# Two-layer four-branch recurrent sequence mixer with gated merge and RMS norms

A Trainium2 kernel in Tile, and a series of changes to it. Each change is traced through the code, then its result is given.

Each of two layers normalises and transposes x into hn, then streams weight units through proj_T and proj_N, where every product is three float32r matmuls on hi and lo halves. PE writes the projections into four pm banks. The consume callbacks evacuate them on ScalarE and VectorE into SBUF tiles of the tags "h" and "tm" and into sm. The four branches are generators that pump advances by credit after each consume and drain finishes. They use four px banks, and merge adds their gated outputs into md. Semaphores derived from tile accesses order the engines, and a tile takes its slot at its first write, in code order within a tag.

## The inputs

The reference program's inputs, by name, type and shape:

~~~text
x: float32 [1, 512, 1024]
norm_g: float32 [2, 1024]
w_in: float32 [2, 1024, 10768]
a_conv_w: float32 [2, 4, 512]
a_conv_b: float32 [2, 512]
a_gate_a_w: float32 [2, 8, 64, 64]
a_gate_a_b: float32 [2, 512]
a_gate_x_w: float32 [2, 8, 64, 64]
a_gate_x_b: float32 [2, 512]
a_lambda: float32 [2, 512]
b_conv_w: float32 [2, 4, 1024]
b_conv_b: float32 [2, 1024]
b_dt_bias: float32 [2, 8]
b_a_log: float32 [2, 8]
b_d_skip: float32 [2, 8]
b_norm_g: float32 [2, 512]
c_i_bias: float32 [2, 4]
c_f_bias: float32 [2, 4]
c_norm_g: float32 [2, 512]
d_norm_g: float32 [2, 512]
w_branch: float32 [2, 4, 512, 1024]
w_out: float32 [2, 1024, 1024]
final_norm_g: float32 [1024]
~~~

## The kernel

This version passes the check below.

~~~python
import math
from contextlib import ExitStack
import concourse.bass as bass
import concourse.tile as tile
from concourse import mybir
from concourse._compat import with_exitstack
F32 = mybir.dt.float32
F32R = mybir.dt.float32r
AF = mybir.ActivationFunctionType
ALU = mybir.AluOpType
AX = mybir.AxisListType
L = 2
S = 512
D = 1024
P = 128
NT = S // P
W = 512
EPS = 1e-6
KT = D // P
OFF = {}
_o = 0
for _n, _w in (("ax", 512), ("az", 512), ("xbc", 1024), ("bz", 512), ("dt", 8),
               ("cq", 512), ("ck", 512), ("cv", 512), ("co", 512), ("cz", 512),
               ("ci", 4), ("cf", 4), ("dq", 256), ("dk", 256), ("dv", 512),
               ("dz", 512), ("g", 4096)):
    OFF[_n] = _o
    _o += _w
BLOCKS = (
    [("cv", 1)]
    + [("ax", b) for b in range(2)]
    + [("xbc", b) for b in range(4)]
    + [("bz", b) for b in range(2)]
    + [("cq", b) for b in range(2)]
    + [("ck", b) for b in range(2)]
    + [("az", b) for b in range(2)]
)
def plan():
    u = []
    def proj(name, b, w=256):
        for h in range(2):
            u.append(("in", OFF[name] + 256 * b, h))
    def merge(n):
        for b in range(4):
            proj("g", 4 * n + b)
            u.append(("br", n, 256 * b))
    def two(*names):
        for name in names:
            for b in range(2):
                proj(name, b)
    for name, b in BLOCKS:
        proj(name, b)
    merge(0)
    merge(1)
    proj("dq", 0)
    proj("dk", 0)
    two("dv", "co", "cz", "dz")
    merge(2)
    merge(3)
    for b in range(4):
        for h in range(2):
            u.append(("out", 256 * b, h))
    return u
PLAN = plan()
NU = len(PLAN)
WARM = 13
C_ID, C_TRI, C_MID, C_NEG, C_DE, C_CD, C_KD, C_N = (
    0, 128, 256, 384, 512, 516, 518, 522)
D_DM, D_DS, D_COS, D_SIN, D_N = 0, 512, 768, 1024, 1280
(G_NORM, G_ACW, G_ACB, G_ABA, G_ABX, G_LAM, G_BCW, G_BCB, G_BN, G_CN, G_DN, G_N) = (
    0, 8, 24, 28, 32, 36, 40, 72, 80, 84, 88, 92)
@with_exitstack
def body(ctx, tc, x_in, wu, wz, ag, pp, br, fg, cst, cstd, out, xs, rows):
    nc = tc.nc
    mm, V, A, G = nc.tensor.matmul, nc.vector, nc.scalar, nc.gpsimd
    cp = ctx.enter_context(tc.tile_pool(name="cp", bufs=1))
    lp = ctx.enter_context(tc.tile_pool(name="lp", bufs=1))
    wp = ctx.enter_context(tc.tile_pool(name="wp", bufs=1))
    hp = ctx.enter_context(tc.tile_pool(name="hp", bufs=1))
    sp = ctx.enter_context(tc.tile_pool(name="sp", bufs=1))
    pm = ctx.enter_context(tc.tile_pool(name="pm", bufs=4, space=bass.MemoryType.PSUM))
    px = ctx.enter_context(tc.tile_pool(name="px", bufs=8 - 4, space=bass.MemoryType.PSUM))
    NH = 36
    NTR = 10
    NTM = 5
    uid = [0]
    def nm(s):
        uid[0] += 1
        return f"{s}_{uid[0]}"
    def heap(name, shape=(P, 512), dt=F32):
        return hp.tile(list(shape), dt, name=nm(name), tag="h", bufs=NH)
    def tran(name, shape=(P, 512), dt=F32):
        return hp.tile(list(shape), dt, name=nm(name), tag="t", bufs=NTR)
    def tmain(name, shape=(P, 512), dt=F32):
        return hp.tile(list(shape), dt, name=nm(name), tag="tm", bufs=NTM)
    def small(name, shape, bufs=2):
        return sp.tile(list(shape), F32, name=nm(name), tag=name, bufs=bufs)
    def psm(shape=(P, 512)):
        return pm.tile(list(shape), F32, name=nm("pm"), tag="pm")
    def psx(shape=(P, 512)):
        return px.tile(list(shape), F32, name=nm("px"), tag="px")
    def bc(ap, n):
        return ap.unsqueeze(len(ap.shape)).to_broadcast(list(ap.shape) + [n])
    def bc1(ap, n):
        sh = list(ap.shape)
        return ap.unsqueeze(1).to_broadcast([sh[0], n] + sh[1:])
    c = cp.tile([P, C_N], F32, name="cst_sb")
    ident = c[:, C_ID:C_ID + P]
    tri = c[:, C_TRI:C_TRI + P]
    mid = c[:, C_MID:C_MID + P]
    neg = c[:, C_NEG:C_NEG + P]
    prm = [cp.tile([P, G_N], F32, name=f"pp{l}") for l in range(L)]
    brd = [cp.tile([P, 32], F32, name=f"br{l}") for l in range(L)]
    xt = {}
    def load(dst, src):
        tc.keep_in_program_order(nc.sync.dma_start(dst, src))
    def load_x(src, t, h):
        xt[t, h] = heap("x")
        load(xt[t, h], src[t * P:(t + 1) * P, h * 512:(h + 1) * 512])
    ones = cp.tile([P, P], F32, name="ones")
    mhalf = cp.tile([P, 4], F32, name="mhalf")
    phalf = cp.tile([P, 1], F32, name="phalf")
    ptiny = cp.tile([P, 1], F32, name="ptiny")
    pscale = cp.tile([P, 1], F32, name="pscale")
    cd = cp.tile([P, D_N], F32, name="cstd_sb")
    sD = cp.tile([P, 2, 2, P], F32, name="sD")
    with tc.high_priority():
        load_x(x_in, 0, 0)
        load(ident, cst[:, C_ID:C_ID + P])
        load_x(x_in, 0, 1)
        load(prm[0], pp[0])
        V.memset(ones, 1.0)
        G.memset(mhalf, -0.5)
        warm = psx([P, P])
        for _ in range(WARM):
            mm(warm, ones, ones, start=True, stop=True)
    def late_loads():
        load(brd[0], br[0:1, :].to_broadcast([P, 32]))
        load(c[:, P:], cst[:, P:])
        load(cd, cstd)
        for l in range(1, L):
            load(prm[l], pp[l])
            load(brd[l], br[l:l + 1, :].to_broadcast([P, 32]))
        G.memset(sD, 0.0)
        G.memset(phalf, 0.5)
        G.memset(ptiny, 1e-17)
        G.memset(pscale, 20.0 * math.log(2.0))
    class Stream:
        def __init__(self):
            self.nxt = 0
            self.ready = {}
        def load(self):
            i = self.nxt
            self.nxt += 1
            l, r = divmod(i, NU + 2)
            with tc.high_priority():
                if r < 2:
                    n = 4 * 272
                    src = wz[l, r]
                else:
                    n = 1024
                    src = wu[l * NU + r - 2]
                raw = wp.tile([P, n], F32, name=nm("wr"), tag="wr", bufs=3)
                load(raw, src)
                hi = wp.tile([P, n], F32R, name=nm("wh"), tag="wh", bufs=4)
                lo = wp.tile([P, n], F32R, name=nm("wl"), tag="wl", bufs=4)
                A.copy(hi, raw)
                V.tensor_tensor(lo, raw, hi.bitcast(F32), ALU.subtract)
            self.ready[i] = (hi, lo)
        def get(self, i):
            while self.nxt < min(i + 5, L * (NU + 2)):
                self.load()
            return self.ready.pop(i)
    ws = Stream()
    upos = [0]
    def take(n):
        r = [ws.get(upos[0] + j) for j in range(n)]
        upos[0] += n
        return r
    jobs = []
    credit = [0.0]
    def pump(us):
        credit[0] = min(credit[0] + us, 6.0)
        while jobs and credit[0] > 0:
            try:
                credit[0] -= next(jobs[0][0]) / jobs[0][1]
            except StopIteration:
                jobs.pop(0)
    def drain(job):
        while any(j[0] is job for j in jobs):
            for _ in jobs[0][0]:
                pass
            jobs.pop(0)
    def start(job, rate):
        jobs.append((job, rate))
        return job
    def mm3(ps, lh, ll, rh, rl, first, last):
        mm(ps, lh, rh, start=first, stop=False)
        mm(ps, lh, rl, start=False, stop=False)
        mm(ps, ll, rh, start=False, stop=last)
    def proj_T(acts, consume, nu=2):
        us = take(nu)
        for ct in range(2):
            ps = psm()
            n = 4 * nu
            for j in range(n):
                hi, lo = us[j // 4]
                o = (j % 4) * 256 + ct * P
                mm3(ps, hi[:, o:o + P], lo[:, o:o + P], acts[j][0], acts[j][1],
                    j == 0, j == n - 1)
            consume(ct, ps)
            pump(0.65 * n)
    def proj_N(acts, consume, w=256):
        us = take(2)
        for t in range(NT):
            ps = psm()
            for j in range(8):
                hi, lo = us[j // 4]
                o = (j % 4) * w
                s = slice(t * P, (t + 1) * P)
                mm3(ps[:, :w], acts[j][0][:, s], acts[j][1][:, s],
                    hi[:, o:o + w], lo[:, o:o + w], j == 0, j == 7)
            consume(t, ps)
            pump(2.6)
    def split(hi, lo, src, scale):
        A.activation(hi, src, AF.Copy, scale=scale)
        V.scalar_tensor_tensor(lo, src, scale, hi.bitcast(F32), ALU.mult, ALU.subtract)
    def pair(name):
        return heap(name + "h", dt=F32R), heap(name + "l", dt=F32R)
    def rsqrt(dst, src, mul, n):
        V.tensor_scalar(dst, src, mul, EPS, ALU.mult, ALU.add)
        G.tensor_tensor(dst, dst, mhalf[:, :n], ALU.pow)
    def transpose4(src, w=P):
        ps = psx()
        for j in range(4):
            nc.tensor.transpose(ps[:, j * P:(j + 1) * P], src[:, j * P:(j + 1) * P], ident)
        return ps
    def softplus(dst, v, shape):
        m = small("spm", shape)
        e = small("spe", shape)
        w2 = small("spw", shape)
        V.scalar_tensor_tensor(m, v, -1.0, v, ALU.mult, ALU.max)
        A.activation(e, m, AF.Exp, scale=-1.0)
        V.tensor_scalar(m, e, 2.0, None, ALU.add)
        V.reciprocal(m, m)
        V.tensor_tensor(e, e, m, ALU.mult)
        V.tensor_tensor(w2, e, e, ALU.mult)
        V.tensor_scalar(m, w2, 1.0 / 17, None, ALU.mult)
        for k in (15, 13, 11, 9, 7, 5, 3):
            V.scalar_tensor_tensor(m, m, 1.0 / k, w2, ALU.add, ALU.mult)
        V.scalar_tensor_tensor(m, m, 1.0, e, ALU.add, ALU.mult)
        V.tensor_scalar(e, v, 0.0, None, ALU.max)
        V.scalar_tensor_tensor(dst, m, 2.0, e, ALU.mult, ALU.add)
    def gate2(dst, z):
        A.activation(dst, z, AF.Tanh, scale=0.5)
        V.scalar_tensor_tensor(dst, dst, 1.0, z, ALU.add, ALU.mult)
    ssq = {}
    def square_sum(l, t, col, ap):
        junk = tran("sq")
        A.activation(junk[:, :ap.shape[1]], ap, AF.Square, accum_out=ssq[l][:, t, col:col + 1])
    def partial_sum(l, t):
        v = small("xp", [P, 1], 4)
        V.tensor_reduce(v, ssq[l][:, t, 0:3], AX.X, ALU.add)
        V.tensor_scalar(v, v, 1.0 / D, EPS, ALU.mult, ALU.add)
        return v
    def rstd_of(l, t, part):
        r = small("xr", [P, 1], 4)
        V.tensor_scalar(r, ssq[l][:, t, 3:4], 1.0 / D, part, ALU.mult, ALU.add)
        G.tensor_tensor(r, r, mhalf[:, :1], ALU.pow)
        return r
    def norm_scale(l, t, part):
        r = rstd_of(l, t, part)
        xn = [tmain("xn") for _ in range(2)]
        if l == 0:
            dg = small("dg", [P, P], 2)
            V.tensor_scalar(dg, ident, r, None, ALU.mult)
            return xn, [xt[t, h] for h in range(2)], dg
        for h in range(2):
            V.tensor_scalar(xn[h], xt[t, h], r, None, ALU.mult)
        return xn, xn, None
    def norm_turn(l, t, xs_, hn):
        xn, src, dg = xs_
        for h in range(2):
            ps = psx()
            for j in range(4):
                s = slice(j * P, (j + 1) * P)
                if dg is None:
                    nc.tensor.transpose(ps[:, s], src[h][:, s], ident)
                else:
                    mm(ps[:, s], src[h][:, s], dg, start=True, stop=True)
            o = (slice(None), slice(4 * h, 4 * h + 4), slice(t * P, (t + 1) * P))
            g = prm[l][:, G_NORM + 4 * h:G_NORM + 4 * h + 4]
            V.tensor_tensor(xn[h].rearrange("p (k s) -> p k s", k=4),
                            ps.rearrange("p (k s) -> p k s", k=4), bc(g, P), ALU.mult)
            v = xn[h].rearrange("p (k s) -> p k s", k=4)
            A.copy(hn[0][o], v)
            V.tensor_tensor(hn[1][o], v, hn[0].bitcast(F32)[o], ALU.subtract)
    def new_hn():
        return [hp.tile([P, KT, S], F32R, name=nm("hn"), tag=f"hn{j}", bufs=1) for j in range(2)]
    def load_gates(l):
        r = []
        for j in range(2):
            t = tran("agw")
            nc.scalar.dma_start(t, ag[l, :, 512 * j:512 * j + 512])
            r.append([hp.tile([P, 512], F32R, name=nm("ag"), tag="ag", bufs=4) for _ in range(2)])
            A.copy(r[j][0], t)
            V.tensor_tensor(r[j][1], t, r[j][0].bitcast(F32), ALU.subtract)
        return r
    def conv(ps, p, cw, cb):
        acc = heap("cv")
        A.activation(acc, ps, AF.Identity, scale=p[:, cw + 3:cw + 4], bias=p[:, cb:cb + 1])
        for k in range(1, 4):
            V.scalar_tensor_tensor(acc[:, k:], ps[:, :S - k], p[:, cw + 3 - k:cw + 4 - k],
                                   acc[:, k:], ALU.mult, ALU.add)
        return acc
    def branch_a(l, xcs, agt, ksp, km2):
        p = prm[l]
        rs, es, xs_ = [], [], []
        for ct in range(4):
            xh, xl = tran("xh", dt=F32R), tran("xl", dt=F32R)
            A.copy(xh, xcs[ct])
            V.tensor_tensor(xl, xcs[ct], xh.bitcast(F32), ALU.subtract)
            xs_.append((xh, xl))
            yield 0.6
        for ct in range(4):
            xc = xcs[ct]
            for j, gb in ((1, G_ABX), (0, G_ABA)):
                ps = psx()
                o = slice(ct * P, (ct + 1) * P)
                mm3(ps, agt[j][0][:, o], agt[j][1][:, o], xs_[ct][0], xs_[ct][1], True, True)
                sg = heap("sg") if j == 0 else tran("sg")
                A.activation(sg, ps, AF.Sigmoid, bias=p[:, gb + ct:gb + ct + 1])
                if j == 1:
                    V.tensor_tensor(xc, xc, sg, ALU.mult)
                else:
                    rs.append(sg)
            yield 1.0
        for ct in range(4):
            e = heap("eA")
            A.activation(e, rs[ct], AF.Exp, scale=km2[:, ct:ct + 1])
            A.activation(rs[ct], rs[ct], AF.Tanh, scale=ksp[:, ct:ct + 1])
            A.activation(e, e, AF.Identity, scale=0.5, bias=phalf)
            es.append(e)
            yield 1.0
        qs = [heap("qA") for _ in range(4)]
        with tc.high_priority():
            for ct in range(4):
                A.activation(qs[ct], rs[ct], AF.Ln, scale=2.0 ** 40, bias=ptiny)
        yield 1.0
        for ct in range(4):
            A.activation(qs[ct], qs[ct], AF.Exp, scale=-0.5, bias=pscale)
        yield 1.0
        for ct in range(4):
            xc, t, q, e = xcs[ct], rs[ct], qs[ct], es[ct]
            d, s = tran("dA"), tran("sA")
            V.tensor_tensor(s, t, q, ALU.mult)
            V.scalar_tensor_tensor(d, t, 1.0, e, ALU.add, ALU.mult)
            V.scalar_tensor_tensor(e, d, 2.0, e, ALU.subtract, ALU.mult)
            A.activation(d, s, AF.Square)
            yield 1.2
            V.tensor_tensor(xc, xc, e, ALU.mult)
            V.tensor_tensor(d, t, d, ALU.subtract)
            V.tensor_tensor(d, d, q, ALU.mult)
            V.scalar_tensor_tensor(t, t, 1.0, e, ALU.subtract, ALU.mult)
            V.scalar_tensor_tensor(s, d, 0.5, s, ALU.mult, ALU.add)
            yield 1.2
            V.scalar_tensor_tensor(s, s, -2.0, xc, ALU.mult, ALU.mult)
            V.tensor_tensor_scan(xc, t, s, 0.0, ALU.mult, ALU.add)
            yield 1.2
    def layer(l, hn):
        p, b = prm[l], brd[l]
        sm = lp.tile([P, NT, 16], F32, name=nm("sm"), tag="sm", bufs=1)
        v1 = []
        for t in range(NT):
            v1.append(heap("v1", [P, 4, 129]))
            tc.keep_in_program_order(G.memset(v1[t][:, :, 128:129], 1.0))
        def use_v(blk):
            def f(t, ps):
                if blk == 0:
                    V.tensor_tensor(sm[:, t, :], ps[:, 256:272], b[:, 0:16], ALU.add)
                A.copy(v1[t][:, 2 * blk:2 * blk + 2, 0:128],
                       ps[:, 0:256].rearrange("p (h d) -> p h d", d=P))
            return f
        proj_N(hn, use_v(0), 272)
        proj_N(hn, use_v(1))
        agt = load_gates(l)
        half = lp.tile([P, 52], F32, name=nm("half"), tag="half", bufs=1)
        V.tensor_scalar(half[:, 0:40], p[:, G_BCW:G_BCW + 40], 0.5, None, ALU.mult)
        V.tensor_scalar(half[:, 40:44], p[:, G_BN:G_BN + 4], 0.5, None, ALU.mult)
        V.tensor_scalar(half[:, 44:48], p[:, G_CN:G_CN + 4], 0.25, None, ALU.mult)
        V.tensor_scalar(half[:, 48:52], p[:, G_DN:G_DN + 4], 0.5, None, ALU.mult)
        ksp = lp.tile([P, 4], F32, name=nm("ksp"), tag="ksp", bufs=1)
        nl = small("nl", [P, 4])
        V.tensor_scalar(nl, p[:, G_LAM:G_LAM + 4], -1.0, None, ALU.mult)
        softplus(ksp, nl, [P, 4])
        km2 = lp.tile([P, 4], F32, name=nm("km2"), tag="km2", bufs=1)
        V.tensor_scalar(km2, ksp, -8.0, None, ALU.mult)
        V.tensor_scalar(ksp, ksp, 4.0, None, ALU.mult)
        na = lp.tile([P, 8], F32, name=nm("na"), tag="na", bufs=1)
        A.activation(na, b[:, 16:24], AF.Exp)
        a = lp.tile([P, NT, 12], F32, name=nm("a"), tag="a", bufs=1)
        dt_ = lp.tile([P, NT, 12], F32, name=nm("dt"), tag="dt", bufs=1)
        V.tensor_scalar(sm[:, :, 8:12], sm[:, :, 8:12], -1.0, None, ALU.mult)
        softplus(dt_, sm[:, :, 0:12], [P, NT, 12])
        V.scalar_tensor_tensor(a[:, :, 0:8], dt_[:, :, 0:8], -1.0, bc1(na, NT), ALU.mult, ALU.mult)
        V.tensor_scalar(a[:, :, 8:12], dt_[:, :, 8:12], -1.0, None, ALU.mult)
        ps = psx([P, 3, NT, 12])
        mm(ps[:, 0], tri, a, start=True, stop=True)
        mm(ps[:, 1], ones, a, start=True, stop=True)
        mm(ps[:, 2], mid, a, start=True, stop=True)
        ea = lp.tile([P, 2, NT, 8], F32, name=nm("ea"), tag="ea", bufs=1)
        A.activation(ea, ps[:, 0:2, :, 0:8], AF.Exp)
        fcs = lp.tile([P, 2, NT, 4], F32, name=nm("fcs"), tag="fcs", bufs=1)
        V.tensor_copy(fcs, ps[:, 0:2, :, 8:12])
        am = lp.tile([P, NT, 12], F32, name=nm("am"), tag="am", bufs=1)
        V.tensor_copy(am[:, :, 0:8], ps[:, 2, :, 0:8])
        V.tensor_tensor(am[:, :, 8:12], sm[:, :, 12:16], ps[:, 2, :, 8:12], ALU.subtract)
        psf, psi = psx([4, 512]), psx([4, 512])
        for t in range(NT):
            s = slice(t * P, (t + 1) * P)
            nc.tensor.transpose(psf[:, s], a[:, t, 8:12], ident)
            nc.tensor.transpose(psi[:, s], sm[:, t, 12:16], ident)
        fT = tran("fT", [4, 512])
        A.copy(fT, psf)
        mT = heap("mT", [4, 512])
        V.tensor_tensor_scan(mT, fT, psi, 0.0, ALU.add, ALU.max)
        psB, psC = psx([8, 512]), psx([4, 512])
        for t in range(NT):
            s = slice(t * P, (t + 1) * P)
            mm(psB[:, s], a[:, t, 0:8], mid, start=True, stop=True)
            mm(psC[:, s], a[:, t, 8:12], mid, start=True, stop=True)
        rB, rC = tran("rB", [8, 512]), tran("rC", [4, 512])
        A.copy(rB, psB)
        nc.sync.dma_start(rows[l, 0:8], rB)
        V.tensor_tensor(rC, psC, mT, ALU.subtract)
        nc.sync.dma_start(rows[l, 8:12], rC)
        mk = small("mk", [4, NT, 4])
        mTv = mT.rearrange("h (t s) -> h t s", s=P)
        V.tensor_tensor(mk, mTv[:, :, P - 1:P].to_broadcast([4, NT, 4]),
                        bc1(c[0:4, C_KD:C_KD + 4], NT), ALU.mult)
        ps = psx([P, 2, NT, 4])
        mm(ps[:, 0], ones[0:4, :], mk, start=True, stop=True)
        for t in range(NT):
            nc.tensor.transpose(ps[:, 1, t, :], mT[:, t * P:(t + 1) * P], ident[0:4, 0:4])
        mend = small("mend", [P, NT + 1, 4])
        V.memset(mend[:, 0, :], 0.0)
        V.tensor_copy(mend[:, 1:, :], ps[:, 0])
        mtok = small("mtok", [P, NT, 4])
        V.tensor_copy(mtok, ps[:, 1])
        em = lp.tile([P, NT, 4], F32, name=nm("em"), tag="em", bufs=1)
        A.activation(em, mtok, AF.Exp, scale=-1.0)
        V.tensor_tensor(fcs[:, 0], fcs[:, 0], mend[:, 0:NT, :], ALU.add)
        V.tensor_tensor(fcs[:, 0], fcs[:, 0], mtok, ALU.subtract)
        V.tensor_tensor(fcs[:, 1], fcs[:, 1], mend[:, 0:NT, :], ALU.add)
        V.tensor_tensor(fcs[:, 1], fcs[:, 1], mend[:, 1:, :], ALU.subtract)
        V.tensor_scalar(fcs, fcs, 0.0, None, ALU.min)
        A.activation(fcs, fcs, AF.Exp)
        xcs = [None] * 4
        for blk in range(2):
            def use_ax(ct, ps, blk=blk):
                k = 2 * blk + ct
                xcs[k] = conv(ps, p, G_ACW + 4 * k, G_ACB + k)
            proj_T(hn, use_ax)
        jA = start(branch_a(l, xcs, agt, ksp, km2), 0.3)
        hA = xcs
        xbc = [None] * 8
        for blk in range(4):
            def use_xbc(ct, ps, blk=blk):
                k = 2 * blk + ct
                acc = conv(ps, half, 4 * k, 32 + k)
                t = tmain("th")
                A.activation(t, acc, AF.Tanh)
                V.scalar_tensor_tensor(acc, t, 1.0, acc, ALU.add, ALU.mult)
                xbc[k] = acc
            proj_T(hn, use_xbc)
        def finish(y, t, yT, gcol):
            ps = transpose4(y)
            s = slice(t * P, (t + 1) * P)
            for j in range(4):
                A.activation(yT[j][:, s], ps[:, j * P:(j + 1) * P], AF.Copy,
                             scale=half[:, gcol + j:gcol + j + 1])
        zB = [heap("zB") for _ in range(NT)]
        for blk in range(2):
            def use_bz(t, ps, blk=blk):
                gate2(zB[t][:, 256 * blk:256 * blk + 256], ps[:, 0:256])
            proj_N(hn, use_bz)
        yB = [None] * 4
        jB = start(branch_b(l, b, xbc, zB, am, dt_, ea, yB, finish), 1.1)
        qT, kT = [None] * 4, [None] * 4
        for blk in range(2):
            def use_q(ct, ps, blk=blk):
                k = 2 * blk + ct
                qT[k] = heap("qT")
                A.copy(qT[k], ps)
            proj_T(hn, use_q)
        for blk in range(2):
            def use_k(ct, ps, blk=blk):
                k = 2 * blk + ct
                kT[k] = heap("kT")
                A.activation(kT[k], ps, AF.Copy, scale=float(P) ** -0.5)
            proj_T(hn, use_k)
        drain(jA)
        yA = [None] * 4
        for blk in range(2):
            def use_az(ct, ps, blk=blk):
                k = 2 * blk + ct
                z = heap("yA")
                gate2(z, ps)
                V.scalar_tensor_tensor(z, z, 0.5, hA[k], ALU.mult, ALU.mult)
                yA[k] = z
            proj_T(hn, use_az)
        md = [None] * KT
        mp = [None] * KT
        def merge(n, y):
            yT = []
            for k in range(4):
                h, q = pair("y")
                A.copy(h, y[k])
                V.tensor_tensor(q, y[k], h.bitcast(F32), ALU.subtract)
                yT.append((h, q))
            for blk in range(4):
                th = [None, None]
                def use_g(ct, ps):
                    th[ct] = tmain("tg")
                    A.activation(th[ct], ps, AF.Tanh, scale=0.5)
                def use_up(ct, ps, blk=blk):
                    k = 2 * blk + ct
                    if n == 0:
                        md[k] = heap("md")
                        V.scalar_tensor_tensor(md[k], th[ct], 1.0, ps, ALU.add, ALU.mult)
                        return
                    V.scalar_tensor_tensor(th[ct], th[ct], 1.0, ps, ALU.add, ALU.mult)
                    V.tensor_tensor(md[k], md[k], th[ct], ALU.add)
                    if n == 3:
                        mp[k] = pair("mp")
                        A.activation(mp[k][0], md[k], AF.Copy, scale=0.5)
                        V.scalar_tensor_tensor(mp[k][1], md[k], 0.5, mp[k][0].bitcast(F32),
                                               ALU.mult, ALU.subtract)
                proj_T(hn, use_g)
                proj_T(yT, use_up, 1)
        merge(0, yA)
        drain(jB)
        hC = []
        jC = start(branch_c(l, qT, kT, v1, am, fcs, em, hC), 0.4)
        merge(1, yB)
        qk = [[None] * NT for _ in range(2)]
        for j in range(2):
            cos = cd[:, D_COS + 128 * j:D_COS + 128 * j + 128].rearrange("p (t i) -> p t i", t=NT)
            sin = cd[:, D_SIN + 128 * j:D_SIN + 128 * j + 128].rearrange("p (t i) -> p t i", t=NT)
            def use_qk(t, ps, j=j, cos=cos, sin=sin):
                r = heap("qk", [P, 4, 2, 32])
                v = ps[:, 0:256].rearrange("p (h i) -> p h i", i=32)
                u = tmain("rope", [P, 2, 4, 2, 32])
                V.tensor_tensor(u[:, 0].rearrange("p h e i -> p (h e) i"), v, bc1(cos[:, t, :], 8), ALU.mult)
                V.tensor_tensor(u[:, 1].rearrange("p h e i -> p (h e) i"), v, bc1(sin[:, t, :], 8), ALU.mult)
                V.tensor_tensor(r[:, :, 0, :], u[:, 0, :, 0, :], u[:, 1, :, 1, :], ALU.subtract)
                V.tensor_tensor(r[:, :, 1, :], u[:, 1, :, 0, :], u[:, 0, :, 1, :], ALU.add)
                qk[j][t] = r
            proj_N(hn, use_qk)
        vD = [heap("vD") for _ in range(NT)]
        for blk in range(2):
            def use_vd(t, ps, blk=blk):
                A.copy(vD[t][:, 256 * blk:256 * blk + 256], ps[:, 0:256])
            proj_N(hn, use_vd)
        drain(jC)
        yDr = []
        jD = start(branch_d(qk, vD, yDr), 0.35)
        tC = [heap("tC") for _ in range(NT)]
        for blk in range(2):
            def use_o(t, ps, blk=blk):
                o = slice(256 * blk, 256 * blk + 256)
                A.activation(tC[t][:, o], ps[:, 0:256], AF.Tanh, scale=0.5)
                V.scalar_tensor_tensor(hC[t][:, o], tC[t][:, o], 1.0, hC[t][:, o], ALU.add, ALU.mult)
            proj_N(hn, use_o)
        for blk in range(2):
            def use_cz(t, ps, blk=blk):
                gate2(tC[t][:, 256 * blk:256 * blk + 256], ps[:, 0:256])
            proj_N(hn, use_cz)
        def finish_cd(y, z, yT, mul, gcol):
            for j in range(4):
                yT[j] = heap("yC")
            for t in range(NT):
                head_norm(y[t], z[t], mul)
                yield 1.2
                finish(y[t], t, yT, gcol)
                yield 1.2
        drain(jD)
        yC = [None] * 4
        jF = start(finish_cd(hC, tC, yC, 0.25 / P, 44), 1.0)
        tD = [heap("tD") for _ in range(NT)]
        for blk in range(2):
            def use_dz(t, ps, blk=blk):
                gate2(tD[t][:, 256 * blk:256 * blk + 256], ps[:, 0:256])
            proj_N(hn, use_dz)
        drain(jF)
        yD = [None] * 4
        jG = start(finish_cd(yDr, tD, yD, 1.0 / P, 48), 0.5)
        merge(2, yC)
        drain(jG)
        merge(3, yD)
        src = x_in if l == 0 else xs
        for t in range(NT):
            for h in range(2):
                load_x(src, t, h)
        return mp
    def head_norm(y, z, mul):
        sq = tran("sq")
        A.activation(sq, y, AF.Square)
        ss = small("hs", [P, 4])
        V.tensor_reduce(ss, sq.rearrange("p (h d) -> p h d", d=P), AX.X, ALU.add)
        r = small("hr", [P, 4])
        rsqrt(r, ss, mul, 4)
        y3 = y.rearrange("p (h d) -> p h d", d=P)
        V.tensor_tensor(y3, y3, bc(r, P), ALU.mult)
        V.tensor_tensor(y, y, z, ALU.mult)
    def spread(l, h):
        r = tran("row", [P, NT, P])
        nc.sync.dma_start(r.rearrange("p t l -> p (t l)"), rows[l, h:h + 1, :].to_broadcast([P, 512]))
        return r
    def branch_b(l, b, xbc, zB, am, dt_, ea, yB, finish):
        BT, CT = xbc[4:6], xbc[6:8]
        xd, xdt, Bt = [], [], []
        for t in range(NT):
            s = slice(t * P, (t + 1) * P)
            ps = psx()
            for j in range(4):
                nc.tensor.transpose(ps[:, j * P:(j + 1) * P], xbc[j][:, s], ident)
            v = ps.rearrange("p (h d) -> p h d", d=64)
            xdt.append(heap("xdt"))
            V.tensor_tensor(xdt[t].rearrange("p (h d) -> p h d", d=64), v, bc(dt_[:, t, 0:8], 64), ALU.mult)
            xd.append(heap("xd"))
            V.tensor_tensor(xd[t].rearrange("p (h d) -> p h d", d=64), v, bc(b[:, 24:32], 64), ALU.mult)
            yield 1.3
        for q in range(2):
            ps = psx()
            for j in range(4):
                t, g = 2 * q + j // 2, j % 2
                nc.tensor.transpose(ps[:, j * P:(j + 1) * P], BT[g][:, t * P:(t + 1) * P], ident)
            Bt.append(heap("Bt"))
            A.copy(Bt[q], ps)
        for g in range(2):
            ps = psx()
            for t in range(NT):
                s = slice(t * P, (t + 1) * P)
                mm(ps[:, s], BT[g][:, s], CT[g][:, s], start=True, stop=True)
            cbm = tran("cbm", [P, NT, P])
            V.tensor_tensor(cbm, ps.rearrange("p (t l) -> p t l", l=P), bc1(tri, NT), ALU.mult)
            M = []
            dend = small("dend", [P, NT, 4])
            row = spread(l, 4 * g)
            for e in range(4):
                h = 4 * g + e
                E = heap("E", [P, NT, P])
                for t in range(NT):
                    V.tensor_scalar(E[:, t], row[:, t], am[:, t, h:h + 1], 0.0, ALU.subtract, ALU.min)
                if e < 3:
                    row = spread(l, h + 1)
                A.activation(E, E, AF.Exp)
                V.tensor_copy(dend[:, :, e], E[:, :, P - 1])
                V.tensor_tensor(E, E, cbm, ALU.mult)
                M.append(E)
                yield 1.4
            st = None
            for t in range(NT):
                s = slice(t * P, (t + 1) * P)
                cs = slice(256 * g, 256 * g + 256)
                ps = psx([P, 2, 256])
                for e in range(4):
                    o = 256 * g + 64 * e
                    mm(ps[:, 0, 64 * e:64 * e + 64], M[e][:, t, :], xdt[t][:, o:o + 64], start=True, stop=True)
                if t > 0:
                    mm(ps[:, 1], CT[g][:, s], st, start=True, stop=True)
                if t < NT - 1:
                    xe = tran("xe", [P, 4, 64])
                    V.tensor_tensor(xe, xdt[t][:, cs].rearrange("p (h d) -> p h d", d=64),
                                    bc(dend[:, t, :], 64), ALU.mult)
                    pst = psx([P, 256])
                    mm(pst, Bt[t // 2][:, (t % 2) * 256 + g * P:(t % 2) * 256 + g * P + P],
                       xe.rearrange("p h d -> p (h d)"), start=True, stop=True)
                    new = tran("stB", [P, 256])
                    if t == 0:
                        V.tensor_copy(new, pst)
                    else:
                        V.tensor_tensor(new.rearrange("p (h d) -> p h d", d=64),
                                        st.rearrange("p (h d) -> p h d", d=64),
                                        bc(ea[:, 1, t, 4 * g:4 * g + 4], 64), ALU.mult)
                        V.tensor_tensor(new, new, pst, ALU.add)
                if t > 0:
                    yo = tran("yo", [P, 4, 64])
                    V.tensor_tensor(yo, ps[:, 1].rearrange("p (h d) -> p h d", d=64),
                                    bc(ea[:, 0, t, 4 * g:4 * g + 4], 64), ALU.mult)
                    V.tensor_tensor(xd[t][:, cs], xd[t][:, cs], yo.rearrange("p h d -> p (h d)"), ALU.add)
                V.tensor_tensor(xd[t][:, cs], xd[t][:, cs], ps[:, 0], ALU.add)
                if t < NT - 1:
                    st = new
                yield 1.5
        for j in range(4):
            yB[j] = heap("yB")
        for t in range(NT):
            V.tensor_tensor(xd[t], xd[t], zB[t], ALU.mult)
            sq = tran("sq")
            ss = small("bs", [P, 1])
            A.activation(sq, xd[t], AF.Square, accum_out=ss)
            r = small("brr", [P, 1])
            rsqrt(r, ss, 0.25 / W, 1)
            V.tensor_scalar(xd[t], xd[t], r, None, ALU.mult)
            yield 0.5
            finish(xd[t], t, yB, 40)
            yield 1.2
    def branch_c(l, qT, kT, v1, am, fcs, em, hC):
        Ps, Ks = [], []
        row = spread(l, 8)
        for h in range(4):
            E = tran("EC", [P, NT, P])
            for t in range(NT):
                V.scalar_tensor_tensor(E[:, t], row[:, t], am[:, t, 8 + h:9 + h], neg, ALU.add, ALU.add)
            if h < 3:
                row = spread(l, 9 + h)
            A.activation(E, E, AF.Exp)
            ps = psx([P, NT, P])
            for t in range(NT):
                s = slice(t * P, (t + 1) * P)
                mm(ps[:, t], kT[h][:, s], qT[h][:, s], start=True, stop=True)
            Pm = heap("PC", [P, NT, P])
            V.tensor_tensor(Pm, ps, E, ALU.mult)
            Ps.append(Pm)
            ps = psx([P, NT, P])
            for t in range(NT - 1):
                nc.tensor.transpose(ps[:, t], kT[h][:, t * P:(t + 1) * P], ident)
            ke = heap("ke", [P, NT - 1, P])
            V.tensor_tensor(ke, ps[:, 0:NT - 1], E[:, 0:NT - 1, P - 1:P].to_broadcast([P, NT - 1, P]), ALU.mult)
            Ks.append(ke)
            yield 2.8
        st = None
        for t in range(NT):
            s = slice(t * P, (t + 1) * P)
            num = tran("num", [P, 4, 129])
            for j in range(2):
                hs = slice(2 * j, 2 * j + 2)
                pi = psx([P, 2, 129])
                for i in range(2):
                    h = 2 * j + i
                    mm(pi[:, i], Ps[h][:, t], v1[t][:, h], start=True, stop=True)
                if t == 0:
                    A.copy(num[:, hs], pi)
                    continue
                pq = psx([P, 2, 129])
                for i in range(2):
                    h = 2 * j + i
                    mm(pq[:, i], qT[h][:, s], st[:, h], start=True, stop=True)
                V.tensor_tensor(num[:, hs], pq, bc(fcs[:, 0, t, hs], 129), ALU.mult)
                V.tensor_tensor(num[:, hs], num[:, hs], pi, ALU.add)
            if t < NT - 1:
                new = tran("stC", [P, 4, 129])
                for j in range(2):
                    pc = psx([P, 2, 129])
                    for i in range(2):
                        h = 2 * j + i
                        mm(pc[:, i], Ks[h][:, t], v1[t][:, h], start=True, stop=True)
                    if t == 0:
                        V.tensor_copy(new[:, 2 * j:2 * j + 2], pc)
                    else:
                        for i in range(2):
                            h = 2 * j + i
                            V.scalar_tensor_tensor(new[:, h], st[:, h], fcs[:, 1, t, h:h + 1], pc[:, i],
                                                   ALU.mult, ALU.add)
                st = new
            yield 2.2
            dn = small("dn", [P, 4])
            den = num[:, :, 128]
            V.scalar_tensor_tensor(dn, den, -1.0, den, ALU.mult, ALU.max)
            V.tensor_tensor(dn, dn, em[:, t], ALU.max)
            V.reciprocal(dn, dn)
            h_ = heap("hC")
            V.tensor_tensor(h_.rearrange("p (h d) -> p h d", d=P), num[:, :, 0:128], bc(dn, P), ALU.mult)
            hC.append(h_)
            yield 1.0
    def branch_d(qk, vD, ys):
        qT = [heap("dqT") for _ in range(2)]
        kT = [heap("dkT") for _ in range(2)]
        kd = []
        for t in range(NT):
            s = slice(t * P, (t + 1) * P)
            ps = psx()
            for j in range(4):
                src = qk[j // 2][t].rearrange("p h e i -> p (h e i)")
                o = (j % 2) * P
                nc.tensor.transpose(ps[:, j * P:(j + 1) * P], src[:, o:o + P], ident)
            for j in range(2):
                A.copy(qT[j][:, s], ps[:, j * P:(j + 1) * P])
                A.copy(kT[j][:, s], ps[:, (2 + j) * P:(3 + j) * P])
            if t < NT - 1:
                kv = qk[1][t].rearrange("p h e i -> p h (e i)")
                V.tensor_tensor(kv, kv, bc(c[:, C_DE:C_DE + 4], 64), ALU.mult)
            kd.append(qk[1][t])
            yield 1.0
        qs = []
        for j in range(2):
            q = heap("dqs")
            V.tensor_tensor(q.rearrange("p (t l) -> p t l", l=P), qT[j].rearrange("p (t l) -> p t l", l=P),
                            bc1(cd[:, D_DS + j * P:D_DS + (j + 1) * P], NT), ALU.mult)
            qs.append(q)
        In = []
        for g in range(2):
            ps = [psx([P, NT, P]) for _ in range(2)]
            for t in range(NT):
                s = slice(t * P, (t + 1) * P)
                for i in range(2):
                    r = slice(64 * i, 64 * i + 64)
                    mm(ps[i][:, t], kT[g][r, s], qT[g][r, s], start=True, stop=True)
            for i in range(2):
                h = 2 * g + i
                i_ = heap("In", [P, NT, P])
                V.tensor_tensor(i_, ps[i], bc1(cd[:, D_DM + h * P:D_DM + (h + 1) * P], NT), ALU.mult)
                In.append(i_)
            yield 1.4
        for t in range(NT):
            s = slice(t * P, (t + 1) * P)
            ps = psx([P, 4, P])
            if t > 0:
                for g in range(2):
                    mm(ps[:, 2 * g:2 * g + 2], qs[g][:, s], sD[:, g].rearrange("p i d -> p (i d)"),
                       start=g == 0, stop=False)
            for h in range(4):
                mm(ps[:, h], In[h][:, t], vD[t][:, h * P:(h + 1) * P], start=t == 0 and h == 0, stop=h == 3)
            if t < NT - 1:
                pst = psx([P, 2, P])
                kv = kd[t].rearrange("p h e i -> p h (e i)")
                for h in range(4):
                    r = slice(64 * (h % 2), 64 * (h % 2) + 64)
                    mm(pst[r, h // 2], kv[:, h], vD[t][:, h * P:(h + 1) * P], start=True, stop=True)
                for i in range(2):
                    r = slice(64 * i, 64 * i + 64)
                    if t == 0:
                        V.tensor_copy(sD[r, :, i], pst[r])
                    else:
                        for g in range(2):
                            V.scalar_tensor_tensor(sD[r, g, i], sD[r, g, i], c[r, C_CD + g:C_CD + g + 1],
                                                   pst[r, g], ALU.mult, ALU.add)
            y = heap("yD")
            A.copy(y, ps.rearrange("p h d -> p (h d)"))
            ys.append(y)
            yield 1.2
    ssq[0] = cp.tile([P, NT, 4], F32, name="ssq0")
    hn2 = new_hn()
    hn = [(hn2[0][:, k], hn2[1][:, k]) for k in range(KT)]
    with tc.high_priority():
        V.memset(ssq[0], 0.0)
        load_x(x_in, 1, 0)
        load_x(x_in, 1, 1)
        turn = []
        for t in range(NT):
            for h in range(2):
                square_sum(0, t, 2 * h + 1, xt[t, h])
            ws.load()
            if t < 2:
                for h in range(2):
                    load_x(x_in, t + 2, h)
            turn.append((0, t, norm_scale(0, t, partial_sum(0, t)), hn2))
        for args in turn:
            norm_turn(*args)
        late_loads()
    for l in range(L):
        mp = layer(l, hn)
        ssq[l + 1] = cp.tile([P, NT, 4], F32, name=f"ssq{l + 1}")
        if l + 1 < L:
            hn2 = new_hn()
            hn = [(hn2[0][:, k], hn2[1][:, k]) for k in range(KT)]
        else:
            fgt = []
            for h in range(2):
                fgt.append(hp.tile([P, 512], F32, name=nm("fgt"), tag="ag", bufs=4))
                nc.scalar.dma_start(fgt[h], fg[:, h * 512:(h + 1) * 512].to_broadcast([P, 512]))
        xo, parts, turn = {}, {}, []
        for blk in range(4):
            def use_out(t, ps, blk=blk):
                if turn:
                    norm_turn(*turn.pop())
                x_ = xt[t, blk // 2][:, 256 * (blk % 2):256 * (blk % 2) + 256]
                V.tensor_tensor(x_, x_, ps[:, 0:256], ALU.add)
                square_sum(l + 1, t, blk, x_)
                if blk == 1 and l + 1 == L:
                    xo[t] = heap("xo")
                    V.tensor_tensor(xo[t], xt[t, 0], fgt[0], ALU.mult)
                if blk == 2:
                    parts[t] = partial_sum(l + 1, t)
                if blk < 3:
                    return
                if l + 1 < L:
                    for h in range(2):
                        nc.scalar.dma_start(xs[t * P:(t + 1) * P, h * 512:(h + 1) * 512], xt[t, h])
                    turn.append((l + 1, t, norm_scale(l + 1, t, parts[t]), hn2))
                else:
                    r = rstd_of(l + 1, t, parts[t])
                    for h in range(2):
                        o = xo[t] if h == 0 else tmain("o")
                        if h == 0:
                            A.activation(o, o, AF.Copy, scale=r)
                        else:
                            V.scalar_tensor_tensor(o, xt[t, h], r, fgt[h], ALU.mult, ALU.mult)
                        (nc.scalar if h == 0 else nc.sync).dma_start(
                            out[t * P:(t + 1) * P, h * 512:(h + 1) * 512], o)
            proj_N(mp, use_out)
        if turn:
            norm_turn(*turn.pop())
def _constants(np):
    i = np.arange(P, dtype=np.float64)
    s, t = i[:, None], i[None, :]
    c = np.zeros((P, C_N))
    d = np.zeros((P, D_N))
    c[:, C_ID:C_ID + P] = np.eye(P)
    c[:, C_TRI:C_TRI + P] = s <= t
    c[:, C_MID:C_MID + P] = np.where(s < P // 2, -1.0 * (s > t), s <= t)
    c[:, C_NEG:C_NEG + P] = np.where(s <= t, 0.0, -1e30)
    lg = np.log1p(-np.exp2(-5.0 - np.arange(4)))
    for h in range(4):
        d[:, D_DM + h * P:D_DM + (h + 1) * P] = np.where(t >= s, np.exp(lg[h] * np.maximum(t - s, 0)), 0.0)
        c[:, C_DE + h] = np.exp(lg[h] * (P - 1 - i))
        r = slice(64 * (h % 2), 64 * (h % 2) + 64)
        o = D_DS + (h // 2) * P
        d[r, o:o + P] = np.exp(lg[h] * (t + 1))
        c[r, C_CD + h // 2] = np.exp(lg[h] * P)
        c[h, C_KD + h] = 1.0
    f4 = np.float32
    inv = f4(10000.0) ** (-np.arange(32, dtype=f4) / f4(32))
    ang = (np.arange(S, dtype=f4)[:, None] * inv.astype(f4)).astype(np.float64)
    for j, m in ((0, 1.0), (1, 0.125)):
        for o, f in ((D_COS, np.cos), (D_SIN, np.sin)):
            d[:, o + 128 * j:o + 128 * j + 128] = (m * f(ang)).reshape(NT, P, 32).transpose(1, 0, 2).reshape(P, 128)
    return c.astype(np.float32), d.astype(np.float32)
def kernel(**inputs):
    import numpy as np
    import concourse.bacc as bacc
    from concourse.bass_utils import run_bass_kernel_spmd
    I = {k: np.asarray(v) for k, v in inputs.items()}
    w_in, w_br, w_out = I["w_in"], I["w_branch"], I["w_out"]
    def tile_k(m):
        return m.reshape(4, P, -1).transpose(1, 0, 2).reshape(P, -1)
    wu = np.empty((L * NU, P, 1024), np.float32)
    wz = np.empty((L, 2, P, 4 * 272), np.float32)
    for l in range(L):
        for i, u in enumerate(PLAN):
            if u[0] == "in":
                m = w_in[l, 512 * u[2]:512 * u[2] + 512, u[1]:u[1] + 256]
            elif u[0] == "br":
                m = w_br[l, u[1], :, u[2]:u[2] + 256]
            else:
                m = w_out[l, 512 * u[2]:512 * u[2] + 512, u[1]:u[1] + 256]
            wu[l * NU + i] = tile_k(m)
        for h in range(2):
            rows = w_in[l, 512 * h:512 * h + 512]
            m = np.concatenate([rows[:, OFF["cv"]:OFF["cv"] + 256], rows[:, OFF["dt"]:OFF["dt"] + 8],
                                rows[:, OFF["cf"]:OFF["cf"] + 4], rows[:, OFF["ci"]:OFF["ci"] + 4]], axis=1)
            wz[l, h] = tile_k(m)
    ag = np.zeros((L, P, 2, 4, P), np.float32)
    for j, name in enumerate(("a_gate_a_w", "a_gate_x_w")):
        for ct in range(4):
            for q in range(2):
                r = slice(64 * q, 64 * q + 64)
                ag[:, r, j, ct, r] = I[name][:, 2 * ct + q]
    ag = ag.reshape(L, P, 1024)
    def cols(v):
        return v.reshape(L, -1, P).transpose(0, 2, 1)
    def taps(v):
        return v.reshape(L, 4, -1, P).transpose(0, 3, 2, 1).reshape(L, P, -1)
    pp = np.concatenate([cols(I["norm_g"]), taps(I["a_conv_w"]), cols(I["a_conv_b"]), cols(I["a_gate_a_b"]),
                         cols(I["a_gate_x_b"]), cols(I["a_lambda"]), taps(I["b_conv_w"]), cols(I["b_conv_b"]),
                         cols(I["b_norm_g"]), cols(I["c_norm_g"]), cols(I["d_norm_g"])], axis=2)
    br = np.concatenate([I["b_dt_bias"], I["c_f_bias"], I["c_i_bias"], I["b_a_log"], I["b_d_skip"]], axis=1)
    arrays = {
        "x": I["x"].reshape(S, D), "wu": wu, "wz": wz, "ag": ag, "pp": pp, "br": br,
        "fg": I["final_norm_g"].reshape(1, D),
    }
    arrays["cst"], arrays["cstd"] = _constants(np)
    arrays = {k: np.ascontiguousarray(v) for k, v in arrays.items()}
    nc = bacc.Bacc("TRN2", target_bir_lowering=False, num_devices=1)
    args = [nc.dram_tensor(f"in_{k}_dram", v.shape, mybir.dt.from_np(v.dtype), kind="ExternalInput").ap()
            for k, v in arrays.items()]
    o = nc.dram_tensor("out_0_dram", (S, D), F32, kind="ExternalOutput").ap()
    with tile.TileContext(nc) as tc:
        with tc.tile_pool(name="dram", bufs=1, space=bass.MemoryType.DRAM) as dp:
            xs = dp.tile([S, D], F32, name="xs")
            rows = dp.tile([L, 12, S], F32, name="rows")
            body(tc, *args, o, xs, rows)
    r = run_bass_kernel_spmd(nc, [{f"in_{k}_dram": v for k, v in arrays.items()}], core_ids=[0])
    return r.results[0]["out_0_dram"].reshape(1, S, D)
~~~

## The check

Each version is built for the chip and then run in the instruction-level simulator with its race detector on. The run must end, and the outputs must be finite and agree with the reference within bounds. A version can fail by a data race (a PSUM bank conflict among them), a semaphore race, a deadlock, NaN or inf, wrong values, a read of memory that it has not written, or a refusal by the build. The simulator fills memory that was never written with NaN and refuses most reads of bytes that still belong to an earlier tile. Tile gives a tile its slot at its first write; tiles of one tag take their slots in the order in which the code first writes them, while other ready work may be reordered; a deadlock over slots is found when the kernel is built.

## Change 1, to the kernel above

~~~diff
--- before.py
+++ after.py
@@ -122,7 +122,6 @@
     ptiny = cp.tile([P, 1], F32, name="ptiny")
     pscale = cp.tile([P, 1], F32, name="pscale")
     cd = cp.tile([P, D_N], F32, name="cstd_sb")
-    sD = cp.tile([P, 2, 2, P], F32, name="sD")
     with tc.high_priority():
         load_x(x_in, 0, 0)
         load(ident, cst[:, C_ID:C_ID + P])
@@ -140,7 +139,6 @@
         for l in range(1, L):
             load(prm[l], pp[l])
             load(brd[l], br[l:l + 1, :].to_broadcast([P, 32]))
-        G.memset(sD, 0.0)
         G.memset(phalf, 0.5)
         G.memset(ptiny, 1e-17)
         G.memset(pscale, 20.0 * math.log(2.0))
@@ -800,45 +798,45 @@
                             bc1(cd[:, D_DS + j * P:D_DS + (j + 1) * P], NT), ALU.mult)
             qs.append(q)
         In = []
-        for g in range(2):
-            ps = [psx([P, NT, P]) for _ in range(2)]
+        for h in range(4):
+            r = slice(64 * (h % 2), 64 * (h % 2) + 64)
+            ps = psx([P, NT, P])
             for t in range(NT):
                 s = slice(t * P, (t + 1) * P)
+                mm(ps[:, t], kT[h // 2][r, s], qT[h // 2][r, s], start=True, stop=True)
+            i_ = heap("In", [P, NT, P])
+            V.tensor_tensor(i_, ps, bc1(cd[:, D_DM + h * P:D_DM + (h + 1) * P], NT), ALU.mult)
+            In.append(i_)
+            yield 0.7
+        st = None
+        for t in range(NT):
+            s = slice(t * P, (t + 1) * P)
+            y = heap("yD")
+            yv = y.rearrange("p (i j d) -> p i j d", i=2, j=2)
+            for j in range(2):
+                ps = psx([P, 2, P])
+                r = slice(64 * j, 64 * j + 64)
                 for i in range(2):
-                    r = slice(64 * i, 64 * i + 64)
-                    mm(ps[i][:, t], kT[g][r, s], qT[g][r, s], start=True, stop=True)
-            for i in range(2):
-                h = 2 * g + i
-                i_ = heap("In", [P, NT, P])
-                V.tensor_tensor(i_, ps[i], bc1(cd[:, D_DM + h * P:D_DM + (h + 1) * P], NT), ALU.mult)
-                In.append(i_)
-            yield 1.4
-        for t in range(NT):
-            s = slice(t * P, (t + 1) * P)
-            ps = psx([P, 4, P])
-            if t > 0:
-                for g in range(2):
-                    mm(ps[:, 2 * g:2 * g + 2], qs[g][:, s], sD[:, g].rearrange("p i d -> p (i d)"),
-                       start=g == 0, stop=False)
-            for h in range(4):
-                mm(ps[:, h], In[h][:, t], vD[t][:, h * P:(h + 1) * P], start=t == 0 and h == 0, stop=h == 3)
+                    h = 2 * i + j
+                    mm(ps[:, i], In[h][:, t], vD[t][:, h * P:(h + 1) * P], start=True, stop=t == 0)
+                    if t > 0:
+                        mm(ps[:, i], qs[i][r, s], st[r, i], start=False, stop=True)
+                A.copy(yv[:, :, j], ps)
+            ys.append(y)
             if t < NT - 1:
                 pst = psx([P, 2, P])
                 kv = kd[t].rearrange("p h e i -> p h (e i)")
                 for h in range(4):
                     r = slice(64 * (h % 2), 64 * (h % 2) + 64)
                     mm(pst[r, h // 2], kv[:, h], vD[t][:, h * P:(h + 1) * P], start=True, stop=True)
-                for i in range(2):
-                    r = slice(64 * i, 64 * i + 64)
+                new = tran("stD", [P, 2, P])
+                for j in range(2):
                     if t == 0:
-                        V.tensor_copy(sD[r, :, i], pst[r])
+                        V.tensor_copy(new[:, j], pst[:, j])
                     else:
-                        for g in range(2):
-                            V.scalar_tensor_tensor(sD[r, g, i], sD[r, g, i], c[r, C_CD + g:C_CD + g + 1],
-                                                   pst[r, g], ALU.mult, ALU.add)
-            y = heap("yD")
-            A.copy(y, ps.rearrange("p h d -> p (h d)"))
-            ys.append(y)
+                        V.scalar_tensor_tensor(new[:, j], st[:, j], c[:, C_CD + j:C_CD + j + 1], pst[:, j],
+                                               ALU.mult, ALU.add)
+                st = new
             yield 1.2
     ssq[0] = cp.tile([P, NT, 4], F32, name="ssq0")
     hn2 = new_hn()
~~~

The change drops the zero-padded state sD and rewrites branch_d to work head by head on 64-partition slices, with the state in rotating stD tiles of tag "t". Two things are to be checked: whether each accumulation in ps is complete before the next start=True in its bank, and whether the ten "t" slots keep st live until its last reader without blocking a later first write.

For one j, `ps` holds two blocks of 128 fp32 columns in one bank. Block i = 0 gets its In matmul with start=True and, for t > 0, `mm(ps[:, i], qs[i][r, s], st[r, i], start=False, stop=True)`; only then does block i = 1 issue start=True. The Trainium skill's page "PSUM — Partial Sum Buffer" says that such a start clears the bank's written-bits and not its data, so the finished block 0 stays. The other j has its own bank, and every score and `pst` matmul is a single start and stop. `yv[:, :, j]` puts block i at head 2i + j.

`new[:, j]` for both j fills 128 rows and 256 columns from a `pst` that four heads wrote completely, so `st[r, i]` is all written. Three stD tiles arise per call, two live at once. use_o and use_cz, which run beside jD, take no tran tile, and the ten "t" tiles before them belong to the drained branch_c. The last stD is read at t = 3, where no further "t" slot is needed, so ten slots cannot block.

Verdict: it passes the check.

Result: the version passed the check.

## Change 2, to the kernel above

~~~diff
--- before.py
+++ after.py
@@ -159,12 +159,11 @@
                 else:
                     n = 1024
                     src = wu[l * NU + r - 2]
-                raw = wp.tile([P, n], F32, name=nm("wr"), tag="wr", bufs=3)
-                load(raw, src)
-                hi = wp.tile([P, n], F32R, name=nm("wh"), tag="wh", bufs=4)
-                lo = wp.tile([P, n], F32R, name=nm("wl"), tag="wl", bufs=4)
-                A.copy(hi, raw)
-                V.tensor_tensor(lo, raw, hi.bitcast(F32), ALU.subtract)
+                hi = wp.tile([P, n], F32R, name=nm("wh"), tag="wh", bufs=5)
+                lo = wp.tile([P, n], F32R, name=nm("wl"), tag="wl", bufs=5)
+                tc.keep_in_program_order(G.dma_start(hi, src))
+                A.activation(lo, hi.bitcast(F32), AF.Copy, scale=-1.0)
+                G.dma_start(lo, src, accum_op=ALU.add)
             self.ready[i] = (hi, lo)
         def get(self, i):
             while self.nxt < min(i + 5, L * (NU + 2)):
~~~

The change removes the raw weight tile: hi is loaded directly by a GpSimd DMA, lo is set to minus hi, and a second DMA accumulates src into lo. Two things are to be checked: whether hi as loaded is rounded to F32R so that hi and lo together restore the weight, and whether the accumulating DMA runs after the activation's write of lo and before any matmul reads it.

`hi` is F32R and `src` is F32 DRAM. The Trainium skill's page "DMA: Bandwidth & Descriptors" says that a float32r destination always casts, and that casting and accumulating DMAs must be issued from GpSimd; both `G.dma_start` calls are. So `hi` lands rounded. `A.activation(lo, hi.bitcast(F32), AF.Copy, scale=-1.0)` only flips the sign, and adding `src` leaves src - hi, the residual that the removed subtraction formed from raw.

On `lo` the order of accesses is the activation, the accumulating DMA, then the matmuls of mm3. All name the same tile, so each waits for the one before: the activation for the full count of the `hi` DMA, the second DMA for the activation, PE for the second DMA. No other transfer touches those bytes during the accumulate.

Five slots suffice: take(2) loads through unit i + 5, which reuses unit i's slot after matmuls that need no weight unit but those already loaded. Ten weight tiles of 4,352 bytes take 43,520, under the former eleven's 47,872.

Verdict: it passes the check.

Result: the version passed the check.

## Change 3, on top of change 1

~~~diff
--- before.py
+++ after.py
@@ -122,6 +122,7 @@
     ptiny = cp.tile([P, 1], F32, name="ptiny")
     pscale = cp.tile([P, 1], F32, name="pscale")
     cd = cp.tile([P, D_N], F32, name="cstd_sb")
+    sD = cp.tile([P, 2, 2, P], F32, name="sD")
     with tc.high_priority():
         load_x(x_in, 0, 0)
         load(ident, cst[:, C_ID:C_ID + P])
@@ -157,12 +158,11 @@
                 else:
                     n = 1024
                     src = wu[l * NU + r - 2]
-                raw = wp.tile([P, n], F32, name=nm("wr"), tag="wr", bufs=3)
-                load(raw, src)
-                hi = wp.tile([P, n], F32R, name=nm("wh"), tag="wh", bufs=4)
-                lo = wp.tile([P, n], F32R, name=nm("wl"), tag="wl", bufs=4)
-                A.copy(hi, raw)
-                V.tensor_tensor(lo, raw, hi.bitcast(F32), ALU.subtract)
+                hi = wp.tile([P, n], F32R, name=nm("wh"), tag="wh", bufs=5)
+                lo = wp.tile([P, n], F32R, name=nm("wl"), tag="wl", bufs=5)
+                tc.keep_in_program_order(G.dma_start(hi, src))
+                A.activation(lo, hi.bitcast(F32), AF.Copy, scale=-1.0)
+                G.dma_start(lo, src, accum_op=ALU.add)
             self.ready[i] = (hi, lo)
         def get(self, i):
             while self.nxt < min(i + 5, L * (NU + 2)):
~~~

The change declares sD again without writing or using it, and replaces the raw weight tile with a GpSimd DMA into hi and an accumulating DMA into lo. Two things are to be checked: whether hi as loaded is rounded to F32R so that hi and lo restore the weight, and whether the build accepts sD as a tile that no instruction writes or reads.

The weights in `wu` and `wz` are F32, and `hi` is F32R. A DMA into a float32r destination casts, which GpSimd's software descriptors can do, so `G.dma_start(hi, src)` delivers the rounded value. `lo` is set to its exact negative, and `G.dma_start(lo, src, accum_op=ALU.add)` turns that into src - hi. The activation depends on the first DMA through `hi`, the second DMA on the activation through `lo`, and mm3 on the second DMA, so PE sees a finished pair. With five slots per tag, unit i + 5 waits for unit i's matmuls, whose weights are loaded already.

`sD` is a [P, 2, 2, P] tile, 2,048 bytes per partition, in pool cp. late_loads holds no memset of it, and branch_d takes its state from `st` and `new`, so no instruction names it. A slot is given at a first write; with none there is nothing to wait for, and no unwritten byte is read. Even counted in full, the SBUF pools need 206,528 bytes of about 208 KiB.

Verdict: it passes the check.

Result: the version passed the check.

## Change 4, on top of change 2

~~~diff
--- before.py
+++ after.py
@@ -159,14 +159,14 @@
                 else:
                     n = 1024
                     src = wu[l * NU + r - 2]
-                hi = wp.tile([P, n], F32R, name=nm("wh"), tag="wh", bufs=5)
-                lo = wp.tile([P, n], F32R, name=nm("wl"), tag="wl", bufs=5)
+                hi = wp.tile([P, n], F32R, name=nm("wh"), tag="wh", bufs=6)
+                lo = wp.tile([P, n], F32R, name=nm("wl"), tag="wl", bufs=6)
                 tc.keep_in_program_order(G.dma_start(hi, src))
                 A.activation(lo, hi.bitcast(F32), AF.Copy, scale=-1.0)
                 G.dma_start(lo, src, accum_op=ALU.add)
             self.ready[i] = (hi, lo)
         def get(self, i):
-            while self.nxt < min(i + 5, L * (NU + 2)):
+            while self.nxt < min(i + 6, L * (NU + 2)):
                 self.load()
             return self.ready.pop(i)
     ws = Stream()
~~~

The change raises the slots of tags "wh" and "wl" from five to six each and lets Stream.get load one weight unit further ahead. Two things are to be checked: whether the SBUF pools together fit in a partition with twelve weight slots, and whether a kept-in-order G.dma_start into hi waits only for slot releases that do not depend on instructions ordered behind it.

Every weight slot is sized to the largest unit, 4 × 272 fp32 or 4,352 bytes, so twelve slots take 52,224. With tiles rounded to 32 bytes, cp holds 11,136 and lp 1,600. hp holds 46 slots of 2,080 for "h" and "t" (v1 and num have 4 × 129 fp32), five "tm" of 2,048, two hn of 16,384 and four "ag" of 2,048: 146,880. These four pools sum to 211,840 bytes.

The Trainium skill's page "SBUF — State Buffer" gives 224 KiB per partition less 16 KiB of descriptor scratch, about 208 KiB. At most about 1,200 remain for sp, the last SBUF pool. Its `dg` pair alone takes 1,024, the six softplus tiles 1,152, and the whole pool 3,392. sp cannot be placed.

At the second place, take(2) loads through unit i + 6, which reuses unit i's slot after that unit's matmuls; those need only weights loaded earlier, so there is no circle. The schedule does not matter here, because the pools themselves are refused for space.

Verdict: the build refuses it.

Result: the version was refused by the build.

~~~text
ValueError: Not enough space for pool "sp" with 3.3125 kb per partition, max_allocated=0 in MemoryType.SB. There was 0.96875 kb per partition left
  Pool allocated at kernel.py:79
  line 982, in kernel: body(tc, *args, o, xs, rows)
~~~

## Change 5, on top of change 2

~~~diff
--- before.py
+++ after.py
@@ -140,7 +140,6 @@
         for l in range(1, L):
             load(prm[l], pp[l])
             load(brd[l], br[l:l + 1, :].to_broadcast([P, 32]))
-        G.memset(sD, 0.0)
         G.memset(phalf, 0.5)
         G.memset(ptiny, 1e-17)
         G.memset(pscale, 20.0 * math.log(2.0))
~~~

The change removes the G.memset of sD from late_loads in the version that computes lo with an accumulating DMA. Two things are to be checked: whether every element of sD that the matmul with qs[g] reads has been written by then, and whether layer 1's branch_d replaces all the state that layer 0 left in sD before reading it.

The matmul with `qs[g][:, s]` takes `sD[:, g].rearrange("p i d -> p (i d)")`, that is 128 rows by 256 columns for each g. With the memset gone, the writers are the t == 0 `V.tensor_copy(sD[r, :, i], pst[r])` and the later updates of `sD[r, g, i]`, all with r = 64i to 64i + 63. Rows 0–63 receive block i = 0 and rows 64–127 block i = 1. Rows 0–63 of block 1 and rows 64–127 of block 0 have no writer: 256 of the 512 elements in each partition.

Layer 0's branch_d reaches t = 1 and g = 0 and reads both unwritten quarters. The simulator refuses that read. On a chip, rows 64–127 of qs[g] belong to the second head and would multiply leftovers into the first head's output, so the fault is real.

At the second place, layer 1's t == 0 copies overwrite the same two blocks for both g, and its first read of sD is at t = 1, so no old state survives. The break comes earlier, in layer 0.

Verdict: it reads memory that it has not written, or goes out of bounds.

Result: the version read memory that it had not written, or went out of bounds.

~~~text
RuntimeError: Attempt to read data for sbuf tensor sD_91 (id: 17) accessed memory that's partially uninitialized
~~~

## Change 6, on top of change 1

~~~diff
--- before.py
+++ after.py
@@ -79,7 +79,7 @@
     sp = ctx.enter_context(tc.tile_pool(name="sp", bufs=1))
     pm = ctx.enter_context(tc.tile_pool(name="pm", bufs=4, space=bass.MemoryType.PSUM))
     px = ctx.enter_context(tc.tile_pool(name="px", bufs=8 - 4, space=bass.MemoryType.PSUM))
-    NH = 36
+    NH = 34
     NTR = 10
     NTM = 5
     uid = [0]
@@ -122,6 +122,7 @@
     ptiny = cp.tile([P, 1], F32, name="ptiny")
     pscale = cp.tile([P, 1], F32, name="pscale")
     cd = cp.tile([P, D_N], F32, name="cstd_sb")
+    sD = cp.tile([P, 2, 2, P], F32, name="sD")
     with tc.high_priority():
         load_x(x_in, 0, 0)
         load(ident, cst[:, C_ID:C_ID + P])
@@ -139,6 +140,7 @@
         for l in range(1, L):
             load(prm[l], pp[l])
             load(brd[l], br[l:l + 1, :].to_broadcast([P, 32]))
+        G.memset(sD, 0.0)
         G.memset(phalf, 0.5)
         G.memset(ptiny, 1e-17)
         G.memset(pscale, 20.0 * math.log(2.0))
~~~

The change lowers NH from 36 to 34 in the version with stD state, and restores the declaration and G.memset of sD. Two things are to be checked: whether the "h" tiles live together during branch_b, branch_d and the merges fit 34 slots without a first write waiting on its own successors, and whether sD, written by the memset alone, fits beside the other SBUF tiles.

zB, xd and xdt hold four "h" slots each while branch_b builds M. The code order in the tag follows from pump: 94.4 of credit through `kT[1]` covers branch_a's 89.3 and branch_b up to e = 0 of g = 0, and the pump after `kT[2]` reaches e = 2. By then v1 4, hA 4, qT 4, kT 3, Bt 2, E 2, BT[1], CT[0] and CT[1] are held too: 34 with the twelve above.

The next `E` needs a slot. Both E, xdt, Bt and CT[0] are last read in the t loop, whose `xe` needs `dend` from e = 3, written after e = 2. The later px tiles that consume BT[1], CT[1], qT, kT and v1 are ordered behind t = 0's `pst`, which reads `xe`. xd and zB wait for both g loops, and hA for `heap("yA")`, another "h" write behind e = 2. Nothing is released, and the build stops.

sD is 2,048 bytes with one memset and no reader. The pools sum to 206,720 of about 212,800 bytes, so it fits and plays no part.

Verdict: it deadlocks.

Result: the version deadlocked.

~~~text
DeadlockException: Deadlock detected!
Tile half_1083_6588 (needed by I-6589, InstTensorScalarPtr from kernel.py::387) is waiting for a slot of tag 'half' of pool 'lp' (bufs=1); all of that tag's slots are held by half_91_540.
Tile E_315_1825 (needed by I-1826, InstTensorScalarPtr from kernel.py::654) is waiting for a slot of tag 'h' of pool 'hp' (bufs=34); all of that tag's slots are held by Bt_296_1747, Bt_298_1754, E_303_1766, E_313_1815, cv_128_697, cv_130_727, cv_138_769, cv_140_799, cv_201_1106, cv_212_1159, cv_219_1200, kT_280_1675, kT_282_1704, kT_312_1813, qT_256_1519, qT_260_1552, qT_268_1598, qT_272_1631, v1_61_284, v1_62_286, v1_63_288, v1_64_290, xd_285_1713, xd_288_1722, xd_291_1731, xd_294_1740, xdt_284_1711, xdt_287_1720, xdt_290_1729, xdt_293_1738, zB_223_1218, zB_224_1219, zB_225_1220, zB_226_1221.
[cut]
~~~
